# A change to a kernel

A Trainium2 kernel in Tile. Each change is traced through the code before it is run; then its result is given, and at the end why.

## The inputs

From the reference program:

~~~python
D_MODEL = 2048
BATCH = 1
SEQ = 256
DEPTH = 1
N_BRANCH = 4
BRANCH_W = D_MODEL // 4
FOX_HEADS = 8
FOX_HD = BRANCH_W // FOX_HEADS
Q_BLOCK = 128
CONV_W = BRANCH_W
CONV_K = 31
GLA_HEADS = 4
GLA_DK = BRANCH_W // 2
GLA_DV = BRANCH_W
GLA_HK = GLA_DK // GLA_HEADS
GLA_HV = GLA_DV // GLA_HEADS
GLA_RANK = 16
GLA_TEMP = 16.0
GLA_CHUNK = 16
POOL_GROUPS = 4
POOL_GW = BRANCH_W // POOL_GROUPS
POOL_WINDOWS = (2, 4, 8, 16)
D_FF = 5632
FFN_K = 3
EPS = 1e-6
IN_SIZES = (BRANCH_W, BRANCH_W, BRANCH_W, FOX_HEADS,
            2 * CONV_W,
            GLA_DK, GLA_DK, GLA_DV, GLA_RANK, GLA_DV,
            BRANCH_W,
            N_BRANCH * D_MODEL)
D_IN = sum(IN_SIZES)
kernel_name = "hybrid_fox_conformer_gla_pool_block"
_first_inputs = setup_inputs
_narrow_inputs = setup_inputs
~~~

The reference program's inputs, by name, type and shape:

~~~text
x: float32 [1, 256, 2048]
norm1_g: float32 [1, 2048]
w_in: float32 [1, 2048, 12824]
fox_fb: float32 [1, 8]
fox_qg: float32 [1, 64]
fox_kg: float32 [1, 64]
conv_dw: float32 [1, 31, 512]
conv_db: float32 [1, 512]
conv_ln_g: float32 [1, 512]
conv_ln_b: float32 [1, 512]
gla_wa: float32 [1, 16, 256]
gla_ba: float32 [1, 256]
gla_og: float32 [1, 512]
pool_w: float32 [1, 4, 128, 128]
pool_scale: float32 [1, 512]
gate_b: float32 [1, 8192]
w_branch: float32 [1, 4, 512, 2048]
w_out: float32 [1, 2048, 2048]
norm2_g: float32 [1, 2048]
ffn_up: float32 [1, 2048, 11264]
ffn_dw: float32 [1, 3, 11264]
ffn_db: float32 [1, 11264]
ffn_down: float32 [1, 5632, 2048]
~~~

## The kernel

This version passes the check below. Parts that the changes do not touch are left out, as marked.

~~~python
from contextlib import ExitStack
import numpy as np
import concourse.bass as bass
import concourse.tile as tile
from concourse import mybir
from concourse._compat import with_exitstack
F32 = mybir.dt.float32
F32R = mybir.dt.float32r
U8 = mybir.dt.uint8
AF = mybir.ActivationFunctionType
ALU = mybir.AluOpType
AX = mybir.AxisListType
PSUM = bass.MemoryType.PSUM
P = 128
S = 256
NT = 2
D = 2048
KT = D // P
BW = 512
NB = 4
DFF = 5632
NPAIR = DFF // BW
FH, FD = 8, 64
GH = 4
CK = 31
EPS = 1e-6
C_FOX, W_FOX = 0, 1544
C_CZ = 1544
C_GQ, C_GK = 2568, 2824
C_GV, W_GLA = 3080, 1040
C_PZ = 4120
C_GT = 4632
LEVELS = (64, 32, 16, 8, 4, 2, 1)
NEG = -1e30
LOAD = 4 * BW
WR = 3
DOWN = (3, 3, 2, 2, 1)
WINDOWS = (2, 4, 8, 16)
K_ID = 0
K_T = 128
K_TLO = K_T + 7 * 128
K_TUP = K_TLO + 128
K_M = K_TUP + 128
K_CB = K_M + 7 * 128
K_RC = K_CB + 256
K_SEL = K_RC + 64
K_MS = K_SEL + 1024
K_ALL = K_MS + 2
PAD = 32
V_N2 = 0
V_PS = V_N2 + 16
V_OG = V_PS + 4
V_LG = V_OG + 4
V_LB = V_LG + 4
V_CB = V_LB + 4
V_QG = V_CB + 4
V_KG = V_QG + 1
V_CW = V_KG + 1
V_FW = V_CW + 4 * CK
V_FB = V_FW + 3 * 88
V_ALL = V_FB + 88
VEC = dict(n2=V_N2, ps=V_PS, og=V_OG, lg=V_LG, lb=V_LB, cb=V_CB, qg=V_QG, kg=V_KG, cw=V_CW, fw=V_FW, fb=V_FB)
# ... lines 63 to 69 left out
        up = (t // h) % 2 == 1
# ... lines 71 to 87 left out
def layer(ctx, tc, a):
    nc = tc.nc
    V, A, T = nc.vector, nc.scalar, nc.tensor
    w_in = a["w_in"][0]
    w_out = a["w_out"][0]
    w_branch = a["w_branch"][0]
    ffn_up = a["ffn_up"][0]
    ffn_down = a["ffn_down"][0]
    cst = ctx.enter_context(tc.tile_pool(name="cst", bufs=1))
    ident = cst.tile([P, P], F32, name="ident")
    ones = cst.tile([P, P], F32, name="ones")
    warm = cst.tile([P, 1], F32, name="warm")
    vecT = cst.tile([P, V_ALL], F32, name="vecT")
    rstd = cst.tile([P, NT], F32, name="rstd")
    tri = cst.tile([P, P], F32, name="tri")
    rc = cst.tile([P, 64], F32, name="rc")
    cst.tile([P, PAD // 4], F32, name="pad")
    wp = ctx.enter_context(tc.tile_pool(name="wp", bufs=3))
    ap_ = ctx.enter_context(tc.tile_pool(name="act", bufs=4))
    accp = ctx.enter_context(tc.tile_pool(name="accp", bufs=4, space=PSUM))
    tpp = ctx.enter_context(tc.tile_pool(name="tpp", bufs=2, space=PSUM))
    mxp = ctx.enter_context(tc.tile_pool(name="mxp", bufs=2, space=PSUM))
    V.memset(ones, 1.0)
    A.activation(warm, ones[:, 0:1], AF.Sqrt)
    pw_ = mxp.tile([P, 512], F32, name="mx")
    for _ in range(11):
        T.matmul(pw_[:, :P], ones, ones, start=True, stop=True)
    bg = []
    credit = [0.0]
    def pump(ns):
        credit[0] += ns
        while bg and credit[0] > 0:
            try:
                credit[0] -= next(bg[0])
            except StopIteration:
                bg.pop(0)
        if not bg:
            credit[0] = 0.0
    later = []
    due = []
    steps = [0]
    mark = {}
    def after(n, engine, f):
        due.append((steps[0] + n, engine, f))
    def step(ns):
        steps[0] += 1
        for x in [x for x in due if x[0] <= steps[0]]:
            due.remove(x)
            with tc.issue_after(mark[x[1]].ins):
                x[2]()
        if later:
            f = later.pop(0)
            if f is not None:
                f()
        else:
            pump(ns)
    def flush():
        while later:
            step(0)
    def drain():
        while bg:
            for _ in bg[0]:
                pass
            bg.pop(0)
        credit[0] = 0.0
    def wtile(name, dt, ks, n, size, bufs=None):
        w = wp.tile([P, size], dt, name=name, bufs=bufs)
        return w[:, : ks * BW].rearrange("p (j n) -> p j n", j=ks)[:, :, :n]
    def units(src, c0, n, sizes, loads, rows):
        k0 = have = 0
        loads = list(loads)
        for ks in sizes:
            if k0 == have:
                m = loads.pop(0)
                raw = wtile("wr", F32, m, n, LOAD, WR)
                nc.sync.dma_start(
                    out=raw,
                    in_=src[k0 * P : (k0 + m) * P, c0 : c0 + n].rearrange(rows, p=P),
                )
                base, have = k0, k0 + m
            part = raw[:, k0 - base : k0 - base + ks]
            hi = wtile("wh", F32R, ks, n, 2 * BW)
            mark["A"] = A.copy(out=hi, in_=part)
            lo = wtile("wl", F32R, ks, n, 2 * BW)
            mark["V"] = V.tensor_tensor(out=lo, in0=part, in1=hi.bitcast(F32), op=ALU.subtract)
            yield k0, hi, lo
            k0 += ks
    def product(src, c0, n, stat, sizes=None, loads=None, tail=False, rows="(j p) n -> p j n"):
        nk = len(stat)
        acc = [accp.tile([P, 512], F32, name="acc") for _ in range(NT)]
        for k0, hi, lo in units(src, c0, n, sizes or [2] * (nk // 2), loads or [4] * (nk // 4), rows):
            ks = hi.shape[1]
            for ts in ((0,), (1,)) if tail and k0 + ks == nk else ((0, 1),):
                for j in range(ks):
                    xh, xl = stat[k0 + j]
                    for t in ts:
                        s = slice(t * P, (t + 1) * P)
                        o = acc[t][:, :n]
                        T.matmul(o, xh[:, s], hi[:, j], start=(k0 + j == 0), stop=False)
                        T.matmul(o, xl[:, s], hi[:, j], start=False, stop=False)
                for j in range(ks):
                    xh, _ = stat[k0 + j]
                    for t in ts:
                        s = slice(t * P, (t + 1) * P)
                        T.matmul(
                            acc[t][:, :n], xh[:, s], lo[:, j], start=False, stop=(k0 + j == nk - 1)
                        )
            step(1200.0)
        return acc
    def rsqrt(pool, ssq, n, scale, tag):
        v = pool.tile([P, n], F32, name=tag + "v", tag=tag + "v")
        V.tensor_scalar(v, ssq, scale, EPS, ALU.mult, ALU.add)
        r = pool.tile([P, n], F32, name=tag + "r", tag=tag + "r")
        A.activation(r, v, AF.Sqrt)
        V.reciprocal(out=r, in_=r)
        e = pool.tile([P, n], F32, name=tag + "e", tag=tag + "e")
        V.tensor_tensor(out=e, in0=v, in1=r, op=ALU.mult)
        V.tensor_tensor(out=e, in0=e, in1=r, op=ALU.mult)
        V.tensor_scalar(e, e, -0.5, 1.5, ALU.mult, ALU.add)
        V.tensor_tensor(out=r, in0=r, in1=e, op=ALU.mult)
        return r
    def split_out(hi, lo, src, scale=None):
        if scale is None:
            A.copy(out=hi, in_=src)
            V.tensor_tensor(out=lo, in0=src, in1=hi.bitcast(F32), op=ALU.subtract)
        else:
            A.activation(hi, src, AF.Identity, scale=scale)
            V.scalar_tensor_tensor(
                out=lo, in0=src, scalar=scale, in1=hi.bitcast(F32), op0=ALU.mult, op1=ALU.subtract
            )
    def act_tiles():
        return (
            ap_.tile([P, 4, S], F32R, name="ah", tag="ah"),
            ap_.tile([P, 4, S], F32R, name="al", tag="al"),
        )
    def transposed(get, scales=None, tiles=None):
        hi, lo = tiles or act_tiles()
        for b in range(2):
            pt = tpp.tile([P, 2, S], F32, name="pt")
            for i in range(2):
                for t in range(NT):
                    T.transpose(pt[:, i, t * P : (t + 1) * P], get(t, 2 * b + i), ident)
            if scales is None:
                split_out(hi[:, 2 * b : 2 * b + 2], lo[:, 2 * b : 2 * b + 2], pt)
            else:
                for i in range(2):
                    split_out(hi[:, 2 * b + i], lo[:, 2 * b + i], pt[:, i], scales[2 * b + i])
        return hi, lo
    def stationary(pairs):
        return [(hi[:, j], lo[:, j]) for hi, lo in pairs for j in range(4)]
    with ExitStack() as ph1:
        op_ = ph1.enter_context(tc.tile_pool(name="op", bufs=2))
        p1 = ph1.enter_context(tc.tile_pool(name="p1", bufs=1))
        gp = ph1.enter_context(tc.tile_pool(name="gp", bufs=5))
        y = p1.tile([P, NT, D], F32, name="y")
        n1g = p1.tile([P, 16], F32, name="n1g")
        A.dma_start(out=n1g, in_=a["n1T"])
        hT = [act_tiles() for _ in range(4)]
        hS = stationary(hT)
        xts = [gp.tile([P, 4, S], F32, name="gt") for _ in range(4)]
        sqs = p1.tile([P, 4, S], F32, name="sqs")
        def load_x(*halves):
            for c in halves:
                nc.sync.dma_start(
                    out=xts[c // 2][:, 2 * (c % 2) : 2 * (c % 2) + 2],
                    in_=a["xT"][:, 2 * c * S : (2 * c + 2) * S].rearrange("p (c t) -> p c t", t=S),
                )
        def make_h(*blocks):
            for c in blocks:
                q, i = c // 4, c % 4
                split_out(hT[q][0][:, i], hT[q][1][:, i], xts[q][:, i], n1g[:, c : c + 1])
        late = p1.tile([P, 1], F32, name="late")
        def make_ssq(q):
            if q == 0:
                V.tensor_scalar(late, hT[3][1][:, 3, 0:1].bitcast(F32), 0.0, 0.0, ALU.max, ALU.min)
                A.activation(sqs, xts[q], AF.Square, bias=late)
            else:
                sq = gp.tile([P, 4, S], F32, name="gt")
                A.activation(sq, xts[q], AF.Square, bias=late)
                V.tensor_tensor(out=sqs, in0=sqs, in1=sq, op=ALU.add)
        def make_rstd():
            sx = p1.tile([P, S], F32, name="sqx")
            V.tensor_reduce(out=sx, in_=sqs.rearrange("p c t -> p t c"), axis=AX.X, op=ALU.add)
            ps = mxp.tile([P, 512], F32, name="mx")
            for t in range(NT):
                T.matmul(ps[:, t : t + 1], sx[:, t * P : (t + 1) * P], ones[:, 0:1], start=True, stop=True)
            V.tensor_copy(out=rstd, in_=rsqrt(p1, ps[:, 0:NT], NT, 1.0 / D, "x"))
        def vec(name, i=0):
            return vecT[:, VEC[name] + i : VEC[name] + i + 1]
        def o_tiles():
            return (
                op_.tile([P, 4, S], F32R, name="oh", tag="oh"),
                op_.tile([P, 4, S], F32R, name="ol", tag="ol"),
            )
        def z_scaled(dst, acc, n=BW):
            for t in range(NT):
                A.activation(dst[:, t], acc[t][:, :n], AF.Identity, scale=rstd[:, t : t + 1])
        def z_tok(dst, c0, w, n):
            for b0 in range(0, w, n):
                m = min(n, w - b0)
                z_scaled(dst[:, :, b0 : b0 + m], product(w_in, c0 + b0, m, hS), m)
        def transposed_to(outs, src):
            def half(b):
                pt = tpp.tile([P, 2, S], F32, name="pt")
                for i in range(2):
                    for t in range(NT):
                        c = 2 * b + i
                        T.transpose(
                            pt[:, i, t * P : (t + 1) * P], src[:, t, c * P : (c + 1) * P], ident
                        )
                outs[b](pt)
            later.extend([None, lambda: half(0), lambda: half(1)])
        def gates(n):
            out = []
            for d in range(4):
                bias = gp.tile([P, BW], F32, name="gb", tag="gb", bufs=3)
                col = n * D + d * BW
                nc.sync.dma_start(
                    out=bias, in_=a["gate_b"][0:1, col : col + BW].partition_broadcast(P)
                )
                acc = product(w_in, C_GT + col, BW, hS)
                g = gp.tile([P, NT, BW], F32, name="gt")
                for t in range(NT):
                    V.scalar_tensor_tensor(
                        out=g[:, t], in0=acc[t], scalar=rstd[:, t : t + 1], in1=bias,
                        op0=ALU.mult, op1=ALU.add,
                    )
                A.activation(g, g, AF.Sigmoid)
                out.append(g)
            return out
        def branch(n, g, oT, first=False, done=None):
            st = stationary([oT])
            for d in range(4):
                acc = product(w_branch[n], d * BW, BW, st)
                for t in range(NT):
                    yd = y[:, t, d * BW : (d + 1) * BW]
                    if first:
                        V.tensor_tensor(out=yd, in0=acc[t], in1=g[d][:, t], op=ALU.mult)
                    else:
                        V.tensor_tensor(out=g[d][:, t], in0=acc[t], in1=g[d][:, t], op=ALU.mult)
                        V.tensor_tensor(out=yd, in0=yd, in1=g[d][:, t], op=ALU.add)
                if done is not None:
                    done(d)
        def bcast(ap, dim, n):
            ap = ap.unsqueeze(dim)
            shape = list(ap.shape)
            shape[dim] = n
            return ap.to_broadcast(shape)
        def pool_branch(pp, pw, sA, oT):
            s0, s1 = sA
            sm = pp.tile([P, 4, S], F32, name="pmix")
            for g in range(4):
                src, dst = (s0, s1)
                for i in range(g + 1):
                    sh = 1 << i
                    V.tensor_tensor(
                        out=dst[:, 16:], in0=src[:, g, 16:] if i == 0 else src[:, 16:],
                        in1=src[:, g, 16 - sh : 16 + S - sh] if i == 0 else src[:, 16 - sh : 16 + S - sh],
                        op=ALU.add,
                    )
                    src, dst = dst, (s1 if dst is not s1 else pool_tmp)
                    yield 340
                V.tensor_tensor(
                    out=sm[:, g, 0:16], in0=src[:, 16:32], in1=rc[:, 16 * g : 16 * g + 16], op=ALU.mult
                )
                V.tensor_tensor(
                    out=sm[:, g, 0:16], in0=sm[:, g, 0:16], in1=s0[:, g, 16:32], op=ALU.subtract
                )
                V.scalar_tensor_tensor(
                    out=sm[:, g, 16:], in0=src[:, 32:], scalar=1.0 / WINDOWS[g], in1=s0[:, g, 32:],
                    op0=ALU.mult, op1=ALU.subtract,
                )
                yield 600
            yield 2600
            for g in range(4):
                pm = mxp.tile([P, 512], F32, name="mx")
                T.matmul(pm[:, :S], pw[:, g], sm[:, g], start=True, stop=True)
                split_out(oT[0][:, g], oT[1][:, g], pm[:, :S], vec("ps", g))
                yield 1300
        def conv_branch(pp, up, oT):
            acc = pp.tile([P, 4, S], F32, name="cacc")
            for j in range(CK):
                for c in range(4):
                    if j == 0:
                        V.tensor_scalar(
                            acc[:, c], up[:, c, 0:S], vec("cw", c), vec("cb", c), ALU.mult, ALU.add
                        )
                    else:
                        V.scalar_tensor_tensor(
                            out=acc[:, c], in0=up[:, c, j : j + S], scalar=vec("cw", 4 * j + c),
                            in1=acc[:, c], op0=ALU.mult, op1=ALU.add,
                        )
                    yield 340
            nrm = pp.tile([P, NT, BW], F32, name="cnrm")
            for t in range(NT):
                pt = mxp.tile([P, 512], F32, name="mx")
                for c in range(4):
                    T.transpose(pt[:, c * P : (c + 1) * P], acc[:, c, t * P : (t + 1) * P], ident)
                st = pp.tile([P, 6], F32, name="cst6", bufs=2)
                V.bn_stats(out=st, in_=pt)
                mv = pp.tile([P, 2], F32, name="cmv", bufs=2)
                V.bn_aggr(out=mv, in_=st)
                r = rsqrt(pp, mv[:, 1:2], 1, 1.0, f"cv{t}")
                V.tensor_scalar(nrm[:, t], pt, mv[:, 0:1], r, ALU.subtract, ALU.mult)
                yield 2000
            for b in range(2):
                pt = mxp.tile([P, 512], F32, name="mx")
                ov = pp.tile([P, 2, S], F32, name="cov", bufs=2)
                for i in range(2):
                    c = 2 * b + i
                    for t in range(NT):
                        T.transpose(
                            pt[:, i * S + t * P : i * S + (t + 1) * P],
                            nrm[:, t, c * P : (c + 1) * P], ident,
                        )
                    A.activation(
                        ov[:, i], pt[:, i * S : (i + 1) * S], AF.Silu, bias=vec("lb", c), scale=vec("lg", c)
                    )
                split_out(oT[0][:, 2 * b : 2 * b + 2], oT[1][:, 2 * b : 2 * b + 2], ov)
                yield 700
        def logsig(pp, src, n, tag):
            e = pp.tile([P, n], F32, name=tag + "e")
            A.activation(e, src, AF.Abs)
            A.activation(e, e, AF.Exp, scale=-1.0)
            A.activation(e, e, AF.Ln, bias=1.0)
            return e
        def gla_branch(pp, zc, gqT, gkT, tms, msk, wab, oT):
            aug = pp.tile([32, S], F32, name="aug")
            V.memset(aug, 1.0)
            pa = mxp.tile([P, 512], F32, name="mx")
# ... lines 418 to 420 left out
            lh = pp.tile([P, NT, 256], F32R, name="lh")
            ll = pp.tile([P, NT, 256], F32R, name="ll")
            pl = mxp.tile([P, 512], F32, name="mx")
# ... lines 424 to 428 left out
            e = logsig(pp, pl, 512, "gl")
            la = pp.tile([P, 512], F32, name="la")
# ... lines 431 to 436 left out
            sr = pp.tile([P, NT, BW], F32, name="sr")
            A.activation(sr, zc[:, :, 528:1040], AF.Sigmoid)
            V.tensor_tensor(out=sr, in0=sr, in1=zc[:, :, 528:1040], op=ALU.mult)
            yield 1100
            go = pp.tile([P, NT, BW], F32, name="go")
            gss = pp.tile([P, NT * GH], F32, name="gss")
            X = pp.tile([P, 2, NT, 8, P], F32, name="gx")
            for dt in range(2):
                ds = slice(dt * P, (dt + 1) * P)
                for t in range(NT):
                    for b in range(2):
                        px = mxp.tile([P, 512], F32, name="mx")
# ... lines 449 to 475 left out
            at = pp.tile([P, 2, 4, P], F32, name="at")
            ao = pp.tile([P, 2, 2, P], F32, name="ao")
            for li in (7, 0, 1, 2, 3, 4, 5, 6):
                pss = [mxp.tile([P, 512], F32, name="mx") for _ in range(2)]
# ... lines 480 to 496 left out
            for h in range(2):
                hs = slice(h * 64, (h + 1) * 64)
                ps = mxp.tile([P, 512], F32, name="mx")
# ... lines 500 to 504 left out
            for dt in range(2):
                po = mxp.tile([P, 512], F32, name="mx")
# ... lines 507 to 534 left out
        def o_transposed(src, oT, scales=None):
            for b in range(2):
                pt = mxp.tile([P, 512], F32, name="mx")
# ... lines 538 to 554 left out
        def fox_branch(pp, za, fb, sel, cb, msel, oT):
            rq = pp.tile([P, NT * 16], F32, name="fss")
            for t in range(NT):
                sq = pp.tile([P, 1024], F32, name="fsq")
# ... lines 559 to 571 left out
            qs = pp.tile([P, 1], F32, name="fqs")
            V.tensor_scalar(qs, vec("qg"), vec("kg"), FD**-0.5, ALU.mult, ALU.mult)
            qkT = pp.tile([P, 4, 2, S], F32, name="fqk")
            for pr in range(4):
                pt = mxp.tile([P, 512], F32, name="mx")
# ... lines 577 to 585 left out
            lf = pp.tile([P, NT, 8], F32, name="flf")
# ... lines 587 to 589 left out
            e = logsig(pp, lff, 16, "fl")
            V.tensor_scalar(lff, lff, 0.0, None, ALU.min)
            V.tensor_tensor(out=lff, in0=lff, in1=e, op=ALU.subtract)
            nlf = pp.tile([P, NT, P], F32, name="fnl")
# ... lines 594 to 597 left out
            pc = mxp.tile([P, 512], F32, name="mx")
# ... lines 599 to 603 left out
            ct = pp.tile([P, NT * 8], F32, name="fct")
            V.tensor_copy(out=ct, in_=pc[:, 0:16])
            pn = mxp.tile([P, 512], F32, name="mx")
# ... lines 607 to 611 left out
            ch = pp.tile([P, S], F32R, name="fch")
            V.tensor_copy(out=ch, in_=pn[:, :S])
            cm = pp.tile([P, S], F32, name="fcm")
            V.tensor_scalar(cm, ch.bitcast(F32), msel[:, 1:2], None, ALU.mult)
            cr = pp.tile([P, S], F32R, name="fcr")
# ... lines 617 to 620 left out
            fo = pp.tile([P, NT, BW], F32, name="fo")
            for t in range(NT):
                w = P * (t + 1)
                nh = 4 // (t + 1)
                scs = [pp.tile([P, 4, S], F32, name="fsc", bufs=2) for _ in range(2)]
                for h2 in range(t + 1):
                    pss = [mxp.tile([P, 512], F32, name="mx") for _ in range(2)]
# ... lines 628 to 651 left out
                for hf in range(2):
                    sc = scs[hf]
                    mx = pp.tile([P, 4], F32, name="fmx", bufs=2)
                    V.tensor_reduce(out=mx, in_=sc[:, :, :w], axis=AX.X, op=ALU.max)
                    V.tensor_scalar(mx, mx, -1.0, None, ALU.mult)
                    sm = pp.tile([P, 4], F32, name="fsm", bufs=2)
# ... lines 658 to 664 left out
                    pT = pp.tile([P, NT, 4, P], F32, name="fpT", bufs=2)
                    for s_ in range(t + 1):
                        pt = mxp.tile([P, 512], F32, name="mx")
# ... lines 668 to 672 left out
                    po = mxp.tile([P, 512], F32, name="mx")
# ... lines 674 to 688 left out
        with tc.tile_pool(name="pDB", bufs=1) as pp:
            up = pp.tile([P, 4, CK - 1 + S], F32, name="up")
# ... lines 691 to 698 left out
            sg = gp.tile([P, NT, BW], F32, name="gt")
            def gate_evac():
                for t in range(NT):
                    A.activation(sg[:, t], acc[t], AF.Sigmoid, scale=rstd[:, t : t + 1])
            later += [lambda q=q: make_ssq(q) for q in range(4)] + [make_rstd, gate_evac]
# ... lines 704 to 708 left out
            for t in range(NT):
                V.scalar_tensor_tensor(
                    out=sg[:, t], in0=acca[t], scalar=rstd[:, t : t + 1], in1=sg[:, t],
                    op0=ALU.mult, op1=ALU.mult,
                )
            transposed_to(
                [lambda pt, b=b: A.copy(out=up[:, 2 * b : 2 * b + 2, CK - 1 :], in_=pt) for b in range(2)], sg
            )
            oB = o_tiles()
            later.append(lambda: bg.append(conv_branch(pp, up, oB)))
            pw = pp.tile([P, 4, P], F32, name="pw")
            nc.sync.dma_start(out=pw, in_=a["pool_w"][0].rearrange("g c d -> c g d"))
            s0 = pp.tile([P, 4, 16 + S], F32, name="s0")
            V.memset(s0[:, :, 0:16], 0.0)
            s1 = pp.tile([P, 16 + S], F32, name="s1")
            V.memset(s1[:, 0:16], 0.0)
            pool_tmp = pp.tile([P, 16 + S], F32, name="s2")
            V.memset(pool_tmp[:, 0:16], 0.0)
            zd = gp.tile([P, NT, BW], F32, name="gt")
            z_tok(zd, C_PZ, BW, BW)
            transposed_to(
                [lambda pt, b=b: A.copy(out=s0[:, 2 * b : 2 * b + 2, 16:], in_=pt) for b in range(2)], zd
            )
            oD = o_tiles()
            later.append(lambda: bg.insert(0, pool_branch(pp, pw, (s0, s1), oD)))
# ... lines 734 to 736 left out
        with tc.tile_pool(name="pC", bufs=1) as pp:
            stg = pp.tile([P, 2, NT, 8, P], F32, name="gx").rearrange("p d t l s -> p (d t l s)")[:, : 16 * P]
            A.dma_start(out=stg, in_=a["consts"][:, K_T : K_T + 16 * P])
            tms = pp.tile([P, 9 * P], F32R, name="tms")
            A.copy(out=tms, in_=stg[:, : 9 * P])
            msk = pp.tile([P, 7 * P], U8, name="msk")
            A.copy(out=msk, in_=stg[:, 9 * P :])
            wab = pp.tile([32, 256], F32, name="wab")
            A.dma_start(out=wab[0:16], in_=a["gla_wa"][0])
            A.dma_start(out=wab[16:17], in_=a["gla_ba"])
            gqT = pp.tile([P, 2, S], F32, name="gqT")
            gkT = pp.tile([P, 2, S], F32, name="gkT")
            zc = pp.tile([P, NT, W_GLA], F32, name="zc")
            zq = gp.tile([P, NT, BW], F32, name="gt")
# ... lines 751 to 764 left out
        with tc.tile_pool(name="pA", bufs=1) as pp:
            za = pp.tile([P, NT, W_FOX], F32, name="za")
            fb = pp.tile([P, 8], F32, name="fb")
            A.dma_start(out=fb, in_=a["fox_fb"].partition_broadcast(P))
            cb = pp.tile([P, S], F32, name="cb")
            A.dma_start(out=cb, in_=a["consts"][:, K_CB : K_CB + S])
            sst = pp.tile([P, 1024], F32, name="sst")
            A.dma_start(out=sst, in_=a["consts"][:, K_SEL : K_SEL + 1024])
            sel = pp.tile([P, 8, P], F32R, name="sel")
            A.copy(out=sel.rearrange("p h t -> p (h t)"), in_=sst)
            msel = pp.tile([P, 2], F32, name="msel")
# ... lines 776 to 781 left out
            g = gates(0)
            drain()
            yT = []
            branch(
                0, g, oA,
                done=lambda d: yT.append(
                    transposed(lambda t, i: y[:, t, (4 * d + i) * P : (4 * d + i + 1) * P])
                ),
            )
    hp = ctx.enter_context(tc.tile_pool(name="hp", bufs=4))
    p2 = ctx.enter_context(tc.tile_pool(name="p2", bufs=1))
    x2 = p2.tile([P, NT, D], F32, name="x2")
    nc.sync.dma_start(out=x2, in_=a["x"][0].rearrange("(t p) d -> p t d", p=P))
    yS = stationary(yT)
    h2S = []
    ss2 = p2.tile([P, NT, 4], F32, name="ss2")
    for d in range(4):
        acc = product(w_out, d * BW, BW, yS)
# ... lines 800 to 802 left out
        hi = hp.tile([P, 4, S], F32R, name="h2h", tag="h2h")
        lo = hp.tile([P, 4, S], F32R, name="h2l", tag="h2l")
        for b in range(2):
            pt = tpp.tile([P, 2, S], F32, name="pt")
            for i in range(2):
                c = 4 * d + 2 * b + i
                for t in range(NT):
                    T.transpose(pt[:, i, t * P : (t + 1) * P], x2[:, t, c * P : (c + 1) * P], ident)
            for i in range(2):
                c = 4 * d + 2 * b + i
                split_out(hi[:, 2 * b + i], lo[:, 2 * b + i], pt[:, i], vec("n2", c))
        h2S += stationary([(hi, lo)])
        for t in range(NT):
            sq = p2.tile([P, BW], F32, name="sq2", bufs=2)
# ... lines 817 to 819 left out
    s2 = p2.tile([P, NT], F32, name="s2s")
    V.tensor_reduce(out=s2, in_=ss2, axis=AX.X, op=ALU.add)
    rstd2 = rsqrt(p2, s2, NT, 1.0 / D, "x2")
    up_ = ctx.enter_context(tc.tile_pool(name="fu", bufs=2))
    scr = ctx.enter_context(tc.tile_pool(name="scr", bufs=2, space=bass.MemoryType.DRAM))
    def half(pair, is_v, u):
        n = (NPAIR if is_v else 0) + pair
        acc = product(ffn_up, n * BW, BW, h2S)
        pu = up_.tile([P, 4, NT, P], F32, name="pu")
        for t in range(NT):
            A.activation(
                pu[:, :, t], acc[t].rearrange("p (q x) -> p q x", q=4), AF.Identity, scale=rstd2[:, t : t + 1]
            )
        mem = scr.tile([P, 4 * NT * P], F32, name="mem")
        for q in range(4):
            A.dma_start(
                out=mem[32 * q : 32 * q + 32].rearrange("r (k c) -> k r c", k=4),
                in_=pu[:, q].rearrange("p t x -> p (t x)"),
            )
        pw = up_.tile([P, 4, NT, P], F32, name="pw")
        def fetch():
            A.dma_start(out=pw.rearrange("p k t x -> p (k t x)"), in_=mem)
        zt = up_.tile([P, 4, S], F32, name="zt", bufs=1)
        def turn():
            for t in range(NT):
                V.transpose(
                    out=zt[:, :, t * P : (t + 1) * P].rearrange("p j (k i) -> p j k i", k=4),
                    in_=pw[:, :, t].rearrange("p k (i j) -> p j k i", j=4),
                )
        def conv(c):
            ch = n * 4 + c
            A.activation(
                u[:, c], zt[:, c], AF.Identity, bias=vec("fb", ch), scale=vec("fw", 2 * 88 + ch)
            )
            for sh, tap in ((1, 1), (2, 0)):
                V.scalar_tensor_tensor(
                    out=u[:, c, sh:], in0=zt[:, c, : S - sh], scalar=vec("fw", tap * 88 + ch),
                    in1=u[:, c, sh:], op0=ALU.mult, op1=ALU.add,
                )
            if not is_v:
                A.activation(u[:, c], u[:, c], AF.Silu)
        after(6, "A", fetch)
        after(9, "V", turn)
        for c in range(4):
            after(10 + c, "V", lambda c=c: conv(c))
    def pair_up(pair):
        ua = up_.tile([P, 4, S], F32, name="ua")
        uv = up_.tile([P, 4, S], F32, name="uv")
        hi, lo = act_tiles()
        half(pair, False, ua)
        half(pair, True, uv)
        def glu():
            V.tensor_tensor(out=uv, in0=ua, in1=uv, op=ALU.mult)
            split_out(hi, lo, uv)
        after(14, "V", glu)
        return hi, lo
    out = a["out"][0].rearrange("(t p) d -> p t d", p=P)
    def down(pairs, tiles, last):
        st = stationary(tiles)
        w = ffn_down[pairs[0] * BW : (pairs[-1] + 1) * BW]
        for d in range(4):
            ds = slice(d * BW, (d + 1) * BW)
            acc = product(w, d * BW, BW, st, tail=last and d == 3, rows="(p j) n -> p j n")
            for t in range(NT):
                V.tensor_tensor(out=x2[:, t, ds], in0=acc[t], in1=x2[:, t, ds], op=ALU.add)
                if last:
                    nc.sync.dma_start(out=out[:, t, ds], in_=x2[:, t, ds])
# ... lines 887 to 891 left out
        tiles = []
# ... lines 893 to 898 left out
def feature_columns(inputs):
    cols = [inputs[n][0].reshape(-1, P) for n in ("norm2_g", "pool_scale", "gla_og", "conv_ln_g", "conv_ln_b", "conv_db")]
    cols += [np.tile(inputs[n][0], 2)[None] for n in ("fox_qg", "fox_kg")]
    cols += [inputs["conv_dw"][0].reshape(-1, P)]
    cols += [inputs[n][0].reshape(-1, P, 4).transpose(0, 2, 1).reshape(-1, P) for n in ("ffn_dw", "ffn_db")]
    return np.ascontiguousarray(np.concatenate(cols, axis=0).T)
_INS = [
# ... lines 906 to 909 left out
def kernel(**inputs):
# ... lines 911 to 919 left out
    for n, v in given.items():
        arrays[f"in_{n}"] = v
        args[n] = nc.dram_tensor(f"in_{n}", v.shape, mybir.dt.from_np(v.dtype), kind="ExternalInput").ap()
    args["out"] = nc.dram_tensor("out", (1, S, D), F32, kind="ExternalOutput").ap()
# ... lines 924 to 928 left out
~~~

## The check

Each version is built for the chip and then run in the instruction-level simulator with its race detector on. The run must end, and the outputs must be finite and agree with the reference within bounds. A version can fail by a data race, a semaphore race, a deadlock, NaN or inf, wrong values, a read of memory that it has not written, or a refusal by the build. The simulator fills memory that was never written with NaN and refuses most reads of bytes that still belong to an earlier tile. Tile gives a tile its slot at its first write; tiles of one tag take their slots in the order in which the code first writes them, while other ready work may be reordered; a deadlock over slots is found when the kernel is built.

## Change 1, to the kernel above

~~~diff
--- before.py
+++ after.py
@@ -153,8 +153,8 @@
     def wtile(name, dt, ks, n, size, bufs=None):
         w = wp.tile([P, size], dt, name=name, bufs=bufs)
         return w[:, : ks * BW].rearrange("p (j n) -> p j n", j=ks)[:, :, :n]
-    def units(src, c0, n, sizes, loads, rows):
-        k0 = have = 0
+    def units(src, c0, n, sizes, loads, k0=0):
+        have = k0
         loads = list(loads)
         for ks in sizes:
             if k0 == have:
@@ -162,7 +162,7 @@
                 raw = wtile("wr", F32, m, n, LOAD, WR)
                 nc.sync.dma_start(
                     out=raw,
-                    in_=src[k0 * P : (k0 + m) * P, c0 : c0 + n].rearrange(rows, p=P),
+                    in_=src[k0 * P : (k0 + m) * P, c0 : c0 + n].rearrange("(j p) n -> p j n", p=P),
                 )
                 base, have = k0, k0 + m
             part = raw[:, k0 - base : k0 - base + ks]
@@ -172,10 +172,9 @@
             mark["V"] = V.tensor_tensor(out=lo, in0=part, in1=hi.bitcast(F32), op=ALU.subtract)
             yield k0, hi, lo
             k0 += ks
-    def product(src, c0, n, stat, sizes=None, loads=None, tail=False, rows="(j p) n -> p j n"):
+    def multiply(acc, n, stat, groups, tail=False):
         nk = len(stat)
-        acc = [accp.tile([P, 512], F32, name="acc") for _ in range(NT)]
-        for k0, hi, lo in units(src, c0, n, sizes or [2] * (nk // 2), loads or [4] * (nk // 4), rows):
+        for k0, hi, lo in groups:
             ks = hi.shape[1]
             for ts in ((0,), (1,)) if tail and k0 + ks == nk else ((0, 1),):
                 for j in range(ks):
@@ -193,7 +192,52 @@
                             acc[t][:, :n], xh[:, s], lo[:, j], start=False, stop=(k0 + j == nk - 1)
                         )
             step(1200.0)
+    def acc_tiles():
+        return [accp.tile([P, 512], F32, name="acc") for _ in range(NT)]
+    def product(src, c0, n, stat, sizes=None, loads=None, tail=False):
+        nk = len(stat)
+        acc = acc_tiles()
+        multiply(acc, n, stat, units(src, c0, n, sizes or [2] * (nk // 2), loads or [4] * (nk // 4)), tail)
         return acc
+    def twin(src, c0s, n, stat, cut, done):
+        nk = len(stat)
+        accs = [acc_tiles() for _ in c0s]
+        for k0, k1 in ((0, cut), (cut, nk)):
+            for i, c0 in enumerate(c0s):
+                sizes = [2] * ((k1 - k0) // 2)
+                multiply(accs[i], n, stat, units(src, c0, n, sizes, [4] * ((k1 - k0) // 4), k0))
+                if k1 == nk:
+                    done(i, accs[i])
+    scr = ctx.enter_context(tc.tile_pool(name="scr", bufs=2, space=bass.MemoryType.DRAM))
+    def cols(ap):
+        return ap.rearrange("p (j q i) -> p j q i", q=4, i=32)
+    class Exchange:
+        def __init__(self, pool):
+            self.pool = pool
+            self.pu = pool.tile([P, 4, NT, 4, 32], F32, name="pu")
+        def put(self, t):
+            return self.pu[:, :, t].rearrange("p q j i -> p j q i")
+        def send(self):
+            self.mem = scr.tile([P, 4 * NT * P], F32, name="mem")
+            for q in range(4):
+                A.dma_start(
+                    out=self.mem[32 * q : 32 * q + 32].rearrange("r (k c) -> k r c", k=4),
+                    in_=self.pu[:, q].rearrange("p t j i -> p (t j i)"),
+                )
+        def fetch(self):
+            self.pw = self.pool.tile([P, 4, NT, 4, 32], F32, name="pw")
+            A.dma_start(out=self.pw.rearrange("p k t j i -> p (k t j i)"), in_=self.mem)
+        def turn(self, out):
+            for t in range(NT):
+                V.transpose(
+                    out=out[:, :, t * P : (t + 1) * P].rearrange("p j (k i) -> p j k i", k=4),
+                    in_=self.pw[:, :, t].rearrange("p k j i -> p j k i"),
+                )
+        def go(self, n_fetch, n_turn, out):
+            self.send()
+            after(n_fetch, "A", self.fetch)
+            after(n_turn, "V", lambda: self.turn(out))
+    xq = ctx.enter_context(tc.tile_pool(name="xq", bufs=1))
     def rsqrt(pool, ssq, n, scale, tag):
         v = pool.tile([P, n], F32, name=tag + "v", tag=tag + "v")
         V.tensor_scalar(v, ssq, scale, EPS, ALU.mult, ALU.add)
@@ -220,25 +264,12 @@
             ap_.tile([P, 4, S], F32R, name="ah", tag="ah"),
             ap_.tile([P, 4, S], F32R, name="al", tag="al"),
         )
-    def transposed(get, scales=None, tiles=None):
-        hi, lo = tiles or act_tiles()
-        for b in range(2):
-            pt = tpp.tile([P, 2, S], F32, name="pt")
-            for i in range(2):
-                for t in range(NT):
-                    T.transpose(pt[:, i, t * P : (t + 1) * P], get(t, 2 * b + i), ident)
-            if scales is None:
-                split_out(hi[:, 2 * b : 2 * b + 2], lo[:, 2 * b : 2 * b + 2], pt)
-            else:
-                for i in range(2):
-                    split_out(hi[:, 2 * b + i], lo[:, 2 * b + i], pt[:, i], scales[2 * b + i])
-        return hi, lo
     def stationary(pairs):
         return [(hi[:, j], lo[:, j]) for hi, lo in pairs for j in range(4)]
     with ExitStack() as ph1:
         op_ = ph1.enter_context(tc.tile_pool(name="op", bufs=2))
         p1 = ph1.enter_context(tc.tile_pool(name="p1", bufs=1))
-        gp = ph1.enter_context(tc.tile_pool(name="gp", bufs=5))
+        gp = ph1.enter_context(tc.tile_pool(name="gp", bufs=4))
         y = p1.tile([P, NT, D], F32, name="y")
         n1g = p1.tile([P, 16], F32, name="n1g")
         A.dma_start(out=n1g, in_=a["n1T"])
@@ -257,12 +288,12 @@
                 q, i = c // 4, c % 4
                 split_out(hT[q][0][:, i], hT[q][1][:, i], xts[q][:, i], n1g[:, c : c + 1])
         late = p1.tile([P, 1], F32, name="late")
-        def make_ssq(q):
+        def make_ssq(pp, q):
             if q == 0:
                 V.tensor_scalar(late, hT[3][1][:, 3, 0:1].bitcast(F32), 0.0, 0.0, ALU.max, ALU.min)
                 A.activation(sqs, xts[q], AF.Square, bias=late)
             else:
-                sq = gp.tile([P, 4, S], F32, name="gt")
+                sq = pp.tile([P, 4, S], F32, name="xsq")
                 A.activation(sq, xts[q], AF.Square, bias=late)
                 V.tensor_tensor(out=sqs, in0=sqs, in1=sq, op=ALU.add)
         def make_rstd():
@@ -325,9 +356,14 @@
                         V.tensor_tensor(out=yd, in0=acc[t], in1=g[d][:, t], op=ALU.mult)
                     else:
                         V.tensor_tensor(out=g[d][:, t], in0=acc[t], in1=g[d][:, t], op=ALU.mult)
-                        V.tensor_tensor(out=yd, in0=yd, in1=g[d][:, t], op=ALU.add)
+                        if done is None:
+                            V.tensor_tensor(out=yd, in0=yd, in1=g[d][:, t], op=ALU.add)
+                        else:
+                            if t == 0:
+                                ex = Exchange(xq)
+                            V.tensor_tensor(out=ex.put(t), in0=cols(yd), in1=cols(g[d][:, t]), op=ALU.add)
                 if done is not None:
-                    done(d)
+                    done(ex)
         def bcast(ap, dim, n):
             ap = ap.unsqueeze(dim)
             shape = list(ap.shape)
@@ -405,8 +441,7 @@
                     )
                 split_out(oT[0][:, 2 * b : 2 * b + 2], oT[1][:, 2 * b : 2 * b + 2], ov)
                 yield 700
-        def logsig(pp, src, n, tag):
-            e = pp.tile([P, n], F32, name=tag + "e")
+        def logsig(e, src):
             A.activation(e, src, AF.Abs)
             A.activation(e, e, AF.Exp, scale=-1.0)
             A.activation(e, e, AF.Ln, bias=1.0)
@@ -426,7 +461,8 @@
                     pl[:, t * 256 : (t + 1) * 256], aug[0:17, t * P : (t + 1) * P], wab[0:17],
                     start=True, stop=True,
                 )
-            e = logsig(pp, pl, 512, "gl")
+            go = pp.tile([P, NT, BW], F32, name="go")
+            e = logsig(go[:, 0], pl)
             la = pp.tile([P, 512], F32, name="la")
             V.tensor_scalar(la, pl, 0.0, 1.0 / 16.0, ALU.min, ALU.mult)
             V.scalar_tensor_tensor(
@@ -434,11 +470,10 @@
             )
             split_out(lh.rearrange("p t d -> p (t d)"), ll.rearrange("p t d -> p (t d)"), la)
             yield 5200
-            sr = pp.tile([P, NT, BW], F32, name="sr")
-            A.activation(sr, zc[:, :, 528:1040], AF.Sigmoid)
-            V.tensor_tensor(out=sr, in0=sr, in1=zc[:, :, 528:1040], op=ALU.mult)
+            sr = zc[:, :, 528:1040]
+            A.activation(go, sr, AF.Sigmoid)
+            V.tensor_tensor(out=sr, in0=go, in1=sr, op=ALU.mult)
             yield 1100
-            go = pp.tile([P, NT, BW], F32, name="go")
             gss = pp.tile([P, NT * GH], F32, name="gss")
             X = pp.tile([P, 2, NT, 8, P], F32, name="gx")
             for dt in range(2):
@@ -554,8 +589,9 @@
                 yield 700
         def fox_branch(pp, za, fb, sel, cb, msel, oT):
             rq = pp.tile([P, NT * 16], F32, name="fss")
-            for t in range(NT):
-                sq = pp.tile([P, 1024], F32, name="fsq")
+            fo = pp.tile([P, NT, BW], F32, name="fo")
+            for t in range(NT):
+                sq = fo.rearrange("p t c -> p (t c)")
                 A.activation(sq, za[:, t, 0:1024], AF.Square)
                 V.tensor_reduce(
                     out=rq[:, t * 16 : (t + 1) * 16], in_=sq.rearrange("p (h d) -> p h d", d=FD),
@@ -587,7 +623,7 @@
             for t in range(NT):
                 V.tensor_tensor(out=lf[:, t], in0=za[:, t, 1536:1544], in1=fb, op=ALU.add)
             lff = lf.rearrange("p t h -> p (t h)")
-            e = logsig(pp, lff, 16, "fl")
+            e = logsig(pp.tile([P, 16], F32, name="fle"), lff)
             V.tensor_scalar(lff, lff, 0.0, None, ALU.min)
             V.tensor_tensor(out=lff, in0=lff, in1=e, op=ALU.subtract)
             nlf = pp.tile([P, NT, P], F32, name="fnl")
@@ -618,7 +654,6 @@
                 out=cr, in0=pn[:, :S], scalar=msel[:, 0:1], in1=cm, op0=ALU.mult, op1=ALU.add
             )
             yield 1200
-            fo = pp.tile([P, NT, BW], F32, name="fo")
             for t in range(NT):
                 w = P * (t + 1)
                 nh = 4 // (t + 1)
@@ -696,26 +731,23 @@
             ]
             acc = product(w_in, C_CZ + BW, BW, hS, sizes=(1, 1) + (2,) * 7, loads=(1, 1) + (2,) * 7)
             flush()
-            sg = gp.tile([P, NT, BW], F32, name="gt")
+            sg = pp.tile([P, NT, BW], F32, name="sg")
             def gate_evac():
                 for t in range(NT):
                     A.activation(sg[:, t], acc[t], AF.Sigmoid, scale=rstd[:, t : t + 1])
-            later += [lambda q=q: make_ssq(q) for q in range(4)] + [make_rstd, gate_evac]
+                    A.activation(sg[:, t], sg[:, t], AF.Identity, scale=rstd[:, t : t + 1])
+            later += [lambda q=q: make_ssq(pp, q) for q in range(4)] + [make_rstd, gate_evac]
             acca = product(w_in, C_CZ, BW, hS)
             nc.sync.dma_start(out=ident, in_=a["consts"][:, K_ID : K_ID + P])
             nc.sync.dma_start(out=vecT, in_=a["vecs"])
             nc.sync.dma_start(out=tri, in_=a["consts"][:, K_TUP : K_TUP + P])
             nc.sync.dma_start(out=rc, in_=a["consts"][:, K_RC : K_RC + 64])
-            for t in range(NT):
-                V.scalar_tensor_tensor(
-                    out=sg[:, t], in0=acca[t], scalar=rstd[:, t : t + 1], in1=sg[:, t],
-                    op0=ALU.mult, op1=ALU.mult,
-                )
-            transposed_to(
-                [lambda pt, b=b: A.copy(out=up[:, 2 * b : 2 * b + 2, CK - 1 :], in_=pt) for b in range(2)], sg
-            )
+            ex = Exchange(xq)
+            for t in range(NT):
+                V.tensor_tensor(out=ex.put(t), in0=cols(acca[t]), in1=cols(sg[:, t]), op=ALU.mult)
+            ex.go(5, 7, up[:, :, CK - 1 :])
             oB = o_tiles()
-            later.append(lambda: bg.append(conv_branch(pp, up, oB)))
+            after(7, "V", lambda: bg.append(conv_branch(pp, up, oB)))
             pw = pp.tile([P, 4, P], F32, name="pw")
             nc.sync.dma_start(out=pw, in_=a["pool_w"][0].rearrange("g c d -> c g d"))
             s0 = pp.tile([P, 4, 16 + S], F32, name="s0")
@@ -724,13 +756,13 @@
             V.memset(s1[:, 0:16], 0.0)
             pool_tmp = pp.tile([P, 16 + S], F32, name="s2")
             V.memset(pool_tmp[:, 0:16], 0.0)
-            zd = gp.tile([P, NT, BW], F32, name="gt")
-            z_tok(zd, C_PZ, BW, BW)
-            transposed_to(
-                [lambda pt, b=b: A.copy(out=s0[:, 2 * b : 2 * b + 2, 16:], in_=pt) for b in range(2)], zd
-            )
+            ex = Exchange(xq)
+            acc = product(w_in, C_PZ, BW, hS)
+            for t in range(NT):
+                A.activation(ex.put(t), cols(acc[t]), AF.Identity, scale=rstd[:, t : t + 1])
+            ex.go(5, 7, s0[:, :, 16:])
             oD = o_tiles()
-            later.append(lambda: bg.insert(0, pool_branch(pp, pw, (s0, s1), oD)))
+            after(7, "V", lambda: bg.insert(0, pool_branch(pp, pw, (s0, s1), oD)))
             g = gates(3)
             branch(3, g, oD, first=True)
             drain()
@@ -768,7 +800,7 @@
             A.dma_start(out=fb, in_=a["fox_fb"].partition_broadcast(P))
             cb = pp.tile([P, S], F32, name="cb")
             A.dma_start(out=cb, in_=a["consts"][:, K_CB : K_CB + S])
-            sst = pp.tile([P, 1024], F32, name="sst")
+            sst = pp.tile([P, 4, S], F32, name="fsc", bufs=2).rearrange("p h t -> p (h t)")
             A.dma_start(out=sst, in_=a["consts"][:, K_SEL : K_SEL + 1024])
             sel = pp.tile([P, 8, P], F32R, name="sel")
             A.copy(out=sel.rearrange("p h t -> p (h t)"), in_=sst)
@@ -782,70 +814,54 @@
             g = gates(0)
             drain()
             yT = []
-            branch(
-                0, g, oA,
-                done=lambda d: yT.append(
-                    transposed(lambda t, i: y[:, t, (4 * d + i) * P : (4 * d + i + 1) * P])
-                ),
-            )
+            def y_done(ex):
+                hi, lo = act_tiles()
+                yT.append((hi, lo))
+                yt = xq.tile([P, 4, S], F32, name="yt")
+                ex.go(5, 7, yt)
+                after(8, "V", lambda: split_out(hi, lo, yt))
+            branch(0, g, oA, done=y_done)
     hp = ctx.enter_context(tc.tile_pool(name="hp", bufs=4))
     p2 = ctx.enter_context(tc.tile_pool(name="p2", bufs=1))
     x2 = p2.tile([P, NT, D], F32, name="x2")
     nc.sync.dma_start(out=x2, in_=a["x"][0].rearrange("(t p) d -> p t d", p=P))
     yS = stationary(yT)
-    h2S = []
+    up_ = ctx.enter_context(tc.tile_pool(name="fu", bufs=2))
+    h2 = []
     ss2 = p2.tile([P, NT, 4], F32, name="ss2")
-    for d in range(4):
-        acc = product(w_out, d * BW, BW, yS)
+    def out_done(d, acc):
+        ex = Exchange(up_)
         for t in range(NT):
             xd = x2[:, t, d * BW : (d + 1) * BW]
             V.tensor_tensor(out=xd, in0=acc[t], in1=xd, op=ALU.add)
+            A.copy(out=ex.put(t), in_=cols(xd))
         hi = hp.tile([P, 4, S], F32R, name="h2h", tag="h2h")
         lo = hp.tile([P, 4, S], F32R, name="h2l", tag="h2l")
-        for b in range(2):
-            pt = tpp.tile([P, 2, S], F32, name="pt")
-            for i in range(2):
-                c = 4 * d + 2 * b + i
-                for t in range(NT):
-                    T.transpose(pt[:, i, t * P : (t + 1) * P], x2[:, t, c * P : (c + 1) * P], ident)
-            for i in range(2):
-                c = 4 * d + 2 * b + i
-                split_out(hi[:, 2 * b + i], lo[:, 2 * b + i], pt[:, i], vec("n2", c))
-        h2S += stationary([(hi, lo)])
+        h2.append((hi, lo))
+        xt = up_.tile([P, 4, S], F32, name="zt", bufs=1)
+        ex.go(5, 7, xt)
+        def scaled():
+            for i in range(4):
+                split_out(hi[:, i], lo[:, i], xt[:, i], vec("n2", 4 * d + i))
+        after(8, "V", scaled)
         for t in range(NT):
             sq = p2.tile([P, BW], F32, name="sq2", bufs=2)
             A.activation(
                 sq, x2[:, t, d * BW : (d + 1) * BW], AF.Square, accum_out=ss2[:, t, d : d + 1]
             )
+    twin(w_out, (0, BW), BW, yS, 12, out_done)
+    for d in (2, 3):
+        out_done(d, product(w_out, d * BW, BW, yS))
+    h2S = stationary(h2)
     s2 = p2.tile([P, NT], F32, name="s2s")
     V.tensor_reduce(out=s2, in_=ss2, axis=AX.X, op=ALU.add)
     rstd2 = rsqrt(p2, s2, NT, 1.0 / D, "x2")
-    up_ = ctx.enter_context(tc.tile_pool(name="fu", bufs=2))
-    scr = ctx.enter_context(tc.tile_pool(name="scr", bufs=2, space=bass.MemoryType.DRAM))
-    def half(pair, is_v, u):
+    def half(pair, is_v, u, acc):
         n = (NPAIR if is_v else 0) + pair
-        acc = product(ffn_up, n * BW, BW, h2S)
-        pu = up_.tile([P, 4, NT, P], F32, name="pu")
+        ex = Exchange(up_)
         for t in range(NT):
-            A.activation(
-                pu[:, :, t], acc[t].rearrange("p (q x) -> p q x", q=4), AF.Identity, scale=rstd2[:, t : t + 1]
-            )
-        mem = scr.tile([P, 4 * NT * P], F32, name="mem")
-        for q in range(4):
-            A.dma_start(
-                out=mem[32 * q : 32 * q + 32].rearrange("r (k c) -> k r c", k=4),
-                in_=pu[:, q].rearrange("p t x -> p (t x)"),
-            )
-        pw = up_.tile([P, 4, NT, P], F32, name="pw")
-        def fetch():
-            A.dma_start(out=pw.rearrange("p k t x -> p (k t x)"), in_=mem)
+            A.activation(ex.put(t), cols(acc[t]), AF.Identity, scale=rstd2[:, t : t + 1])
         zt = up_.tile([P, 4, S], F32, name="zt", bufs=1)
-        def turn():
-            for t in range(NT):
-                V.transpose(
-                    out=zt[:, :, t * P : (t + 1) * P].rearrange("p j (k i) -> p j k i", k=4),
-                    in_=pw[:, :, t].rearrange("p k (i j) -> p j k i", j=4),
-                )
         def conv(c):
             ch = n * 4 + c
             A.activation(
@@ -858,16 +874,20 @@
                 )
             if not is_v:
                 A.activation(u[:, c], u[:, c], AF.Silu)
-        after(6, "A", fetch)
-        after(9, "V", turn)
+        ex.go(6, 9, zt)
         for c in range(4):
             after(10 + c, "V", lambda c=c: conv(c))
     def pair_up(pair):
         ua = up_.tile([P, 4, S], F32, name="ua")
         uv = up_.tile([P, 4, S], F32, name="uv")
         hi, lo = act_tiles()
-        half(pair, False, ua)
-        half(pair, True, uv)
+        us = (ua, uv)
+        c0s = [(is_v * NPAIR + pair) * BW for is_v in range(2)]
+        if pair == 0:
+            twin(ffn_up, c0s, BW, h2S, 12, lambda i, acc: half(pair, i, us[i], acc))
+        else:
+            for i in range(2):
+                half(pair, i, us[i], product(ffn_up, c0s[i], BW, h2S))
         def glu():
             V.tensor_tensor(out=uv, in0=ua, in1=uv, op=ALU.mult)
             split_out(hi, lo, uv)
@@ -879,7 +899,7 @@
         w = ffn_down[pairs[0] * BW : (pairs[-1] + 1) * BW]
         for d in range(4):
             ds = slice(d * BW, (d + 1) * BW)
-            acc = product(w, d * BW, BW, st, tail=last and d == 3, rows="(p j) n -> p j n")
+            acc = product(w, d * BW, BW, st, tail=last and d == 3)
             for t in range(NT):
                 V.tensor_tensor(out=x2[:, t, ds], in0=acc[t], in1=x2[:, t, ds], op=ALU.add)
                 if last:
@@ -899,8 +919,7 @@
 def feature_columns(inputs):
     cols = [inputs[n][0].reshape(-1, P) for n in ("norm2_g", "pool_scale", "gla_og", "conv_ln_g", "conv_ln_b", "conv_db")]
     cols += [np.tile(inputs[n][0], 2)[None] for n in ("fox_qg", "fox_kg")]
-    cols += [inputs["conv_dw"][0].reshape(-1, P)]
-    cols += [inputs[n][0].reshape(-1, P, 4).transpose(0, 2, 1).reshape(-1, P) for n in ("ffn_dw", "ffn_db")]
+    cols += [inputs[n][0].reshape(-1, P) for n in ("conv_dw", "ffn_dw", "ffn_db")]
     return np.ascontiguousarray(np.concatenate(cols, axis=0).T)
 _INS = [
     "x", "norm1_g", "w_in", "fox_fb", "fox_qg", "fox_kg", "conv_dw", "conv_db", "conv_ln_g", "conv_ln_b",
~~~

### Trace

1. The diff, hunk by hunk.
 - `units` takes a start `k0` and fixes the row layout to "(j p) n"; tags `wr`, `wh`, `wl` are unchanged.
 - `product` splits into `multiply`, `acc_tiles` and `product`. `twin` runs two column blocks with four `acc` tiles.
 - `scr` (DRAM, bufs=2) moves up. `Exchange` holds tags `pu`, `pw`, `mem`. `xq` is a new pool, bufs=1.
 - `transposed` is removed. `gp` goes from 5 to 4 slots. `make_ssq` uses tag `xsq`.
 - `branch` with `done` writes its sum into `ex.put(t)` instead of `y`.
 - `logsig` writes into a given tile. `sr` becomes a slice of `zc`. `fo` doubles as the square scratch. `sst` shares tag `fsc`.
 - The gated conv input and the pool input go through `Exchange`.
 - `y_done` creates `yT` tiles filled by deferred steps. `out_done` does the same for `h2`, `half` takes `acc`, and pair 0 uses `twin`.
 - `down` and `feature_columns` lose their permuted layouts.

2. Does the Exchange land each channel on the right partition? `cols` reads channel c = 128j + 32q + i. `put` stores it at `pu[p, q, t, j, i]`.
 `send` puts source partition 32k + r into `mem[32q + r]` at (k, t, j, i), and `fetch` copies that to `pw`.
 `V.transpose` works on 32×32 blocks, as the Trainium skill's VectorE page says. Block (q, j, k) maps (r, i) to partition 32q + i, column t·128 + 32k + r.
 For channel 200: j=1, q=2, i=8, so block 1, partition 72, and 128 + 72 = 200. The natural order of `ffn_dw` and `ffn_db` in `feature_columns` fits this, and so does "(j p) n" in `down`. The layout closes.

3. Does `units` with `k0=12` load correctly? `have = k0 = 12`, so the first trip loads m=4: rows 1536 to 2047. `base=12`, and the parts are 0:2 and 2:4. `start` holds only at k=0 and `stop` only at k=15, and the interleaved groups of `twin` keep separate `acc` tiles, each one bank. Two pairs of tiles use all four `accp` slots, and both branch products before them have been evacuated by printed reads. This closes.

4. The conv gate: sg = sigmoid(rstd·z)·rstd, then times `acca`. This equals the former product. `gate_evac` is the sixth entry of `later`, run by the sixth of eight steps of the `acca` product, before `sg` is read. `ex.go(5, 7)` is followed by the eight-step pool product, so the turn is emitted before conv is appended: `after(7)` entries run in list order, turn first. The pool exchange's fetch follows that turn, so `pw` with one slot is free. This closes.

5. Scratch sharing: `go[:, 0]` holds `e` until `la` is formed, then `go` holds the sigmoid until `sr` is formed, and only then the outputs. Tile orders these as same-tile accesses. `fo` is used for squares and reduced before its later use. Some lines of `gla_branch` and `fox_branch` are left out and are not judged. `W_GLA` = 1040 covers columns 528:1040, which hold the gate input; the printed lines show no later read of it.

6. Now the deferral of `yT`. `step` adds one to `steps[0]` and emits only entries of `due` that have come due; `drain` and the end of `branch` emit none of them. In `branch(0, ...)`, `st = stationary([oT])` has 4 entries, so `product` uses `[2] * 2`: two groups, two steps per d.
 Let S be the count after d=0's product. `y_done` runs at S, S+2, S+4 and S+6 for d=0..3. The schedule is:
 - d=0: fetch S+5, turn S+7, split S+8.
 - d=1: fetch S+7, turn S+9, split S+10.
 - d=2: fetch S+9, turn S+11, split S+12.
 - d=3: fetch S+11, turn S+13, split S+14.

7. Are these splits emitted before the code that reads `yT`? The branch ends with the count at S+6. No `step` or `flush` stands between it and `twin(w_out, (0, BW), BW, yS, 12, out_done)`; the printed lines between are pool creation, the load of `x2`, `stationary(yT)`, `h2` and `ss2`.
 First group of `twin`: k0=0, `xh, xl = stat[0]` is `yT[0]`'s hi and lo. `T.matmul(o, xh[:, s], hi[:, j], ...)` is traced with the count at S+6. Only afterwards does `step(1200.0)` reach S+7 and emit `turn` for d=0. `split_out(hi, lo, yt)` for d=0 comes at S+8, after group 1.
 So groups 0 and 1 (k=0..3), every use of `yT[0]` in the first pass, precede its first write.
 Middle trip: group 2 (k=4, 5) is traced at S+8, while `yT[1]` is written at S+10. Groups 4 and 5 (k=8..11) are traced at S+10 and S+11, while `yT[2]` is written at S+12.
 Last: k=12..15 of the first column start at S+18, and `yT[3]` was written at S+14, so only that block is in time.

8. Could Tile reorder the split ahead of the matmul? Dependencies follow traced order: a read followed by a write is write-after-read, so the split must come after the matmul. The fresh `act_tiles` have no earlier writer, and a slot is given only at first write. The matmul therefore reads a tile with no written bytes; the slots of `ah` and `al` belonged to `hT`. The question follows through to a failure.

9. Does the same happen to `h2`? `out_done` for d=0 and d=1 is at T and T+2, for d=2 at T+10, for d=3 at T+18. Splits come at T+8, T+10, T+18 and T+26. Pair 0's `twin` starts at T+18 with k=0..11 and reaches k=12 only after 12 steps, at T+30. All are in time, so the cut of 12 suffices there, where products are eight steps long.

10. Another doubt around branch 0: `mem` comes from `scr`, a DRAM pool with bufs=2, and d=2's `send` at S+4 is traced before d=0's `fetch`, at S+5. Both are on the ScalarE queue. The fetch depends on its own send and on a weight copy with free slots, so the scheduler may place it first; this is possible trouble, not certain.

11. Weighing: the reads of `yT[0]`, `yT[1]` and `yT[2]` before any write are certain on every schedule, being fixed by traced order. The `mem` order ranks below. A slot deadlock at build is the nearest alternative form. The forecast is failure by a read of memory that the tile has not written.

Verdict before the run: it reads memory that it has not written, or goes out of bounds (chance of passing: 4 in 100).

### Result

The version read memory that it had not written, or went out of bounds.

~~~text
RuntimeError: Attempt to read data for sbuf tensor ah_5382 (id: 770) accessed memory that's potentially conflicting with
  - ah_112 (line 264, id: 15)
~~~

## Trying a fix

Steps 6 to 8 found it: ah_5382 is a yT tile read before its split, while its slot still shows ah_112 from hT (line 264). Each block needs its split within six steps; four for the fetch also puts it ahead of the send of step 10.

~~~diff
--- before.py
+++ after.py
@@ -819,6 +819,6 @@
                 yT.append((hi, lo))
                 yt = xq.tile([P, 4, S], F32, name="yt")
-                ex.go(5, 7, yt)
-                after(8, "V", lambda: split_out(hi, lo, yt))
+                ex.go(4, 5, yt)
+                after(6, "V", lambda: split_out(hi, lo, yt))
             branch(0, g, oA, done=y_done)
     hp = ctx.enter_context(tc.tile_pool(name="hp", bufs=4))
~~~

Splits now come at S+6, S+8, S+10 and S+12; the first reads are traced at S+6, S+8, S+10 and S+18, each after the step that emits its split. Fetches at S+4 and S+6 are traced before the sends of d=2 and d=3, and the single `pw` and `yt` slots still alternate. No tile is added. The remaining risk is a later fault so far hidden, as in the left-out lines or the overlapping `zt` uses of pair 0. Chance of passing: 80 in 100.

The patched version passed the check.

The run confirms that with splits at S+6, S+8, S+10 and S+12 no `yT` tile is read unwritten; it was not run on a chip. This cures the fault and keeps the change, giving up one or two steps of slack. "Each block needs its split within six steps" is false for d=3, which has twelve. The `mem` order was not tested alone. In pair 0 the second `turn` is still traced before two `conv` calls of the first half, with one `zt` slot for the two tiles; the pass shows only that this neither deadlocked nor failed in the check.

## Why change 1 failed

The deciding rule is Tile's: conflicting accesses of one tile are ordered as the code traces them, so a read traced before the first write does not wait for that write. The original kernel's `transposed` emitted `split_out` at once inside `done`, so no read of `yT` could be traced first. On a chip (not run) the matmuls would take stale bytes, by the code's order: wrong values.

The trace in hindsight. The forecast was right and its cause is the reported one. Steps 6 and 7 decided it, and their schedule holds when recounted, as do the T counts of step 9 and channel 200 of step 2. One clause of step 7 is false: "every use of `yT[0]` in the first pass" leaves out the second column, whose k=0..3 are also in the first pass of `twin` and are traced at S+12 and S+13, after the write at S+8. The verdict does not rest on it, since the first column's reads come too early anyway. Step 10's doubt about `mem` did not become a build deadlock, since the failing version was built and ran into the read; in the patched version d=0's fetch, at S+4, is traced just before d=2's send. Step 5 leaves parts of `gla_branch` and `fox_branch` unjudged; the pass of the patched version, which keeps those edits, clears them only for the checker.

To carry over. When a change turns an immediate write into one booked a number of steps ahead, count the steps between the booking and the first traced read of each tile, because a read traced first is never ordered behind the later write.
